# Transformer block: linear attentions, cross-attention and squared-ReLU feed-forward in split fp32

A Trainium2 kernel in Tile, and a series of changes to it. Each change is traced through the code, then its result is given.

The kernel runs one block over 768 tokens of two sequences: two linear attentions, cross-attention, and a feed-forward of two matrix products done as seven block products each. For `mm3` and `accumulate` each fp32 operand is split into a high and a low `F32R` part, and the two add three matmuls per pair into a PSUM bank. PSUM is shared out as the tags `d` and `m` with two banks each, `c` with three and `n` with one. In the feed-forward, `prepare` and `prepare2` split weights and inputs into rotating tiles, and the loops over `jobs` multiply and evacuate. The scheduler orders all engines by the tracked reads and writes of tiles, and a tile receives a slot of its tag only when the slot's earlier tile has been released.

## The inputs

The reference program's inputs, by name, type and shape:

~~~text
x_prompt: float32 [1, 256, 1024]
x_sample: float32 [1, 512, 1024]
mem_prompt: float32 [1, 256, 1024]
mem_sample: float32 [1, 256, 1024]
g_mix_pre: float32 [1, 1024]
w_in: float32 [1, 1024, 3504]
mu_prev: float32 [1, 1952]
mu_next: float32 [1, 1952]
w0_f: float32 [1, 512]
w2_f: float32 [1, 64, 512]
w0_b: float32 [1, 512]
w2_b: float32 [1, 64, 512]
a0_f: float32 [1, 512]
a2_f: float32 [1, 64, 512]
a0_b: float32 [1, 512]
a2_b: float32 [1, 64, 512]
g2: float32 [1, 160, 512]
k_k: float32 [1, 512]
k_a: float32 [1, 512]
r_k: float32 [1, 8, 64]
lnx_w: float32 [1, 512]
lnx_b: float32 [1, 512]
gk2_f: float32 [1, 16, 256]
gkb_f: float32 [1, 256]
gk2_b: float32 [1, 16, 256]
gkb_b: float32 [1, 256]
gla_norm_w: float32 [1, 128]
w_out: float32 [1, 1024, 1024]
g_mix_post: float32 [1, 1024]
g_x_pre: float32 [1, 1024]
g_mem: float32 [1, 1024]
wq_x: float32 [1, 1024, 1024]
wkv_x: float32 [1, 1024, 2048]
wo_x: float32 [1, 1024, 1024]
g_x_post: float32 [1, 1024]
g_ffn_pre: float32 [1, 1024]
w_ff1: float32 [1, 1024, 4096]
w_ff2: float32 [1, 4096, 1024]
g_ffn_post: float32 [1, 1024]
~~~

## The kernel

This version passes the check below. Parts that the changes do not touch are left out, as marked.

~~~python
from contextlib import ExitStack
import concourse.bass as bass
import concourse.tile as tile
from concourse import mybir
from concourse.masks import make_identity
from concourse._compat import with_exitstack
F32 = mybir.dt.float32
F32R = mybir.dt.float32r
AF = mybir.ActivationFunctionType
ALU = mybir.AluOpType
PSUM = bass.MemoryType.PSUM
DRAM = bass.MemoryType.DRAM
PE = mybir.EngineType.PE
P = 128
D = 1024
KD = 8
T = 768
SEQS = ((0, 512), (512, 256))
NCH = 12
RW = 512
R_COLS = 1952
DFF = 4096
WBUFS = 4
BKBUFS = 2
X_SCALE = 256 ** -0.5
E_HALF = 0.6065306597126334
@with_exitstack
def kernel_body(ctx: ExitStack, tc: tile.TileContext, I, y_prompt, y_sample):
# ... lines 29 to 33 left out
    def dma(out, in_):
        return nc.sync.dma_start(out=out, in_=in_)
    def order_after(ins, prev):
        if prev is not None:
            tc.add_manual_dep(
                ins.ins,
                prev.ins.name,
                mybir.DependencyInfo(mybir.DependencyClass.NoSync, mybir.DependencyReason.DATA),
                reason="psum group order",
            )
        return ins
    x_in = (I["x_sample"][0], I["x_prompt"][0])
    y_out = (y_sample[0], y_prompt[0])
    def x_rows(i):
        return x_in[0][i * P:(i + 1) * P, :] if i < 4 else x_in[1][(i - 4) * P:(i - 3) * P, :]
    def y_rows(i):
        return y_out[0][i * P:(i + 1) * P, :] if i < 4 else y_out[1][(i - 4) * P:(i - 3) * P, :]
    cp = ctx.enter_context(tc.tile_pool(name="cp", bufs=1, reuse_waits="tile"))
    hp_cm = tc.tile_pool(name="hp", bufs=1, side="right", reuse_waits="tile")
    hp = hp_cm.__enter__()
    wp_cm = tc.tile_pool(name="wp", bufs=2, reuse_waits="tile")
    wp = wp_cm.__enter__()
    dp = ctx.enter_context(tc.tile_pool(name="dp", bufs=1, space=DRAM))
    ps = ctx.enter_context(tc.tile_pool(name="ps", bufs=1, space=PSUM))
    def psd(name):
        return ps.tile([P, 512], F32, tag="d", bufs=2, name=name)
    def psm(name):
        return ps.tile([P, 512], F32, tag="m", bufs=2, name=name)
    def psc(name):
        return ps.tile([P, 512], F32, tag="c", bufs=3, name=name)
    def psn(name):
        return ps.tile([P, 512], F32, tag="n", bufs=1, name=name)
    turn = [0]
    def pst(name):
        turn[0] += 1
        return (psc, psn)[turn[0] % 2](name)
    psy = psc
    hT_hi = hp.tile([P, KD, T], F32R, tag="hh", name="hT_hi")
    hT_lo = hp.tile([P, KD, T], F32R, tag="hl", name="hT_lo")
    rk_cm = tc.tile_pool(name="rk", bufs=1, reuse_waits="tile")
    rk = rk_cm.__enter__()
    lp_cm = tc.tile_pool(name="lp", bufs=1, reuse_waits="tile")
    lp = lp_cm.__enter__()
    ident = cp.tile([P, P], F32, name="ident")
    make_identity(nc, ident)
    ones_bd = cp.tile([P, P], F32, name="ones_bd")
# ... lines 80 to 82 left out
    neg_half = cp.tile([P, 1], F32, name="neg_half")
    dve.memset(neg_half, -0.5)
    eps_kk = cp.tile([P, 1], F32, name="eps_kk")
    dve.memset(eps_kk, 1e-12)
    eps_gn = cp.tile([P, 1], F32, name="eps_gn")
    dve.memset(eps_gn, 64e-5)
    eps_gla = cp.tile([P, 1], F32, name="eps_gla")
    dve.memset(eps_gla, 1e-5)
    def tri_mask(name, cmps):
        m = cp.tile([P, 2, 64], F32, name=name)
        pool.memset(m, 1.0)
        for d, step in enumerate((1, -1)):
            pool.affine_select(out=m[0:64, d, :], in_=m[0:64, d, :], compare_op=cmps, fill=0.0, base=0,
                               pattern=[[step, 64]], channel_multiplier=-step)
        dma(m[64:128], m[0:64])
        return m
    def bc(ap, n):
        return ap.unsqueeze(1).broadcast_to([ap.shape[0], n, ap.shape[1]])
    def fl(ap):
        return ap.rearrange("p a b -> p (a b)")
    def bl(ap, n):
        return ap.unsqueeze(2).broadcast_to([ap.shape[0], ap.shape[1], n])
    HS = (slice(0, 64), slice(64, 128))
    m_incl = tri_mask("m_incl", ALU.is_ge)
    m_strict = tri_mask("m_strict", ALU.is_gt)
    scan_mask = cp.tile([P, T], mybir.dt.bfloat16, name="scan_mask")
    dve.memset(scan_mask, 1.0)
    dve.memset(scan_mask[:, 0:T:64], 0.0)
    def split(hi, lo, src, lo_eng=None):
        if lo_eng is pool:
            pool.tensor_copy(out=hi, in_=src)
        else:
            act.activation(out=hi, in_=src, func=AF.Copy)
        (lo_eng or pool).tensor_tensor(out=lo, in0=src, in1=hi, op=ALU.subtract)
    nraw = [0]
    def load_split(src, hi, lo, lo_eng=None):
        for c0 in range(0, src.shape[-1], 256):
            cs = slice(c0, min(c0 + 256, src.shape[-1]))
            with tc.high_priority():
                raw = wp.tile([P, 256], F32, tag=("wr", "wh", "wl")[nraw[0] % 3], bufs=WBUFS, name="raw")[:, 0:cs.stop - c0]
                nraw[0] += 1
                dma(raw, src[:, cs])
                split(hi[:, cs], lo[:, cs], raw, lo_eng)
    def load_split2(src, hi, lo, lo_eng=None):
        for c0 in range(0, src.shape[-1], 512):
            cs = slice(c0, min(c0 + 512, src.shape[-1]))
            with tc.high_priority():
                raw = lo[:, cs].bitcast(F32)
                dma(raw, src[:, cs])
                split(hi[:, cs], lo[:, cs], raw, lo_eng)
    def rstd_of(sp, src, eps, n, tag, junk=None):
        if junk is None:
            junk = sp.tile([P, n], F32, tag=tag + "j", bufs=1, name="junk")
        ss = sp.tile([P, 1], F32, tag=tag + "s", bufs=4, name="ss")
        act.activation(out=junk, in_=src, func=AF.Square, accum_out=ss)
        ms = sp.tile([P, 1], F32, tag=tag + "m", bufs=4, name="ms")
        pool.tensor_scalar(out=ms, in0=ss, scalar1=1.0 / n, scalar2=eps, op0=ALU.mult, op1=ALU.add)
        rs = sp.tile([P, 1], F32, tag=tag + "r", bufs=4, name="rs")
        pool.tensor_tensor(out=rs, in0=ms, in1=neg_half, op=ALU.pow)
        return rs
    def gain_row(sp, name, tag="grow"):
        g = sp.tile([P, D], F32, tag=tag, bufs=1, name="grow")
        dma(g, I[name].broadcast_to([P, D]))
        return g
    def pre_norm(sp, xt, tag, g, xn=None, junk=None):
        rs = rstd_of(sp, xt, 1e-6, D, tag, junk)
        if xn is None:
            xn = sp.tile([P, D], F32, tag=tag + "xn", bufs=2, name="xn")
        dve.scalar_tensor_tensor(out=xn, in0=xt, scalar=rs, in1=g, op0=ALU.mult, op1=ALU.mult)
        return xn
    def half_to_channels(xn, half, i, hi, lo, psf=psm):
        ts_ = slice(i * P, (i + 1) * P)
        k0 = half * 4
# ... lines 156 to 162 left out
    def to_channels(xn, i, hi, lo):
        for half in range(2):
            half_to_channels([xn[:, half * 512:half * 512 + 512]], half, i, hi, lo)
    def load_block(parts, m, kd=KD, tag="w", kg=2, bufs=WBUFS, raw_bufs=WBUFS, pool_=None):
        sp = pool_ or wp
        res = []
        for k0 in range(0, kd, kg):
            with tc.high_priority():
                raw = sp.tile([P, kg, m], F32, tag=tag + "r", bufs=raw_bufs, name="wraw")
                for src, c0 in parts:
                    dma(raw[:, :, c0:c0 + src.shape[-1]], src[k0 * P:(k0 + kg) * P, :].rearrange("(k p) c -> p k c", p=P))
                hi = sp.tile([P, kg, m], F32R, tag=tag + "h", bufs=bufs, name="whi")
                lo = sp.tile([P, kg, m], F32R, tag=tag + "l", bufs=bufs, name="wlo")
# ... lines 176 to 178 left out
    def load_into(parts, m, hi, lo):
        his, los = ([t[:, k, :] for t in ts for k in range(t.shape[1])] for ts in (hi, lo))
        n = hi[0].shape[1]
        for k0 in range(0, KD, 2):
            raw = wp.tile([P, 2, m], F32, tag=("wr", "wh", "wl")[nraw[0] % 3], bufs=WBUFS, name="wraw")
# ... lines 184 to 189 left out
    def mm3(out, pairs):
        n = 3 * len(pairs)
        i = 0
        for (ah, al), (bh, bl) in pairs:
            for a, b in ((ah, bh), (ah, bl), (al, bh)):
                pe.matmul(out=out, lhsT=a, rhs=b, start=(i == 0), stop=(i == n - 1))
                i += 1
    def channels_product(w, m, hi, lo, seqs=SEQS, wc0=0):
        res = []
        for c0, n in seqs:
            pd = psd("pd")
            mm3(pd[0:m, 0:n], [((wh[:, wc0:wc0 + m], wl[:, wc0:wc0 + m]),
                                (hi[:, k, c0:c0 + n], lo[:, k, c0:c0 + n])) for k, (wh, wl) in enumerate(w)])
            res.append((c0, n, pd))
        return res
    w_in = I["w_in"][0]
    def w_cols(c0, n):
        return w_in[:, c0:c0 + n]
    SMALL = (
# ... lines 209 to 214 left out
    def x_load(i):
        xts[i] = lp.tile([P, D], F32, tag="lo", bufs=6, name=f"xt{i}")
        dma(xts[i], x_rows(i))
    def x_norm(i):
        to_channels(pre_norm(lp, xts[i], "mn", g_mix), i, hT_hi, hT_lo)
    def small_load(i):
        parts, m = SMALL[i], 48 if i == 3 else P
        if i == 0:
            w = load_into(parts, m, *((lp.tile([P, KD, P], F32R, tag="mx", bufs=2, name="sw"),) for _ in range(2)))
        elif i == 1:
            w = load_into(parts, m, *([lp.tile([P, 4, P], F32R, tag="mt", bufs=4, name="sw") for _ in range(2)]
                                      for _ in range(2)))
        elif i == 2:
            w = load_into(parts, m, *((lp.tile([P, KD, P], F32R, tag="sw", bufs=2, name="sw"),) for _ in range(2)))
        else:
            w = load_into(parts, m, *((lp.tile([P, KD, m], F32R, tag="sw3", bufs=2, name="sw"),) for _ in range(2)))
        small_w.append((w, m, lp.tile([m, T], F32, name=f"small{i}")))
    cv = cp.tile([P, P], F32, name="cv")
    mu0 = cp.tile([P, 16], F32, name="mu0")
    ka1 = cp.tile([P, 4], F32, name="ka1")
    rows = lp.tile([P, P], F32, name="rows")
# ... lines 236 to 238 left out
    def vec_rows(name, src, n):
        col[name] = nrow[0]
        dma(rows[nrow[0]:nrow[0] + n, :], src.rearrange("(b p) -> b p", p=P))
        nrow[0] += n
    def columns(a, b):
        t = psm("cvp")
        pe.transpose(out=t[:, 0:P], in_=rows, identity=ident)
        dve.tensor_copy(out=cv[:, a:b], in_=t[:, a:b])
    def cvc(name, i=0):
        return cv[:, col[name] + i:col[name] + i + 1]
# ... lines 249 to 258 left out
    with tc.high_priority(offset=9000):
        g_row = lp.tile([1, D], F32, tag="mnxn", bufs=2, name="g_row")
# ... lines 261 to 275 left out
    ones_row = lp.tile([1, P], F32, name="ones_row")
    dve.memset(ones_row, 1.0)
    g_mix = lp.tile([P, D], F32, tag="grow", name="g_mix")
# ... lines 279 to 286 left out
    def small_part(i, part):
        w, m, st = small_w[i]
        c0 = (512, 0, 256)[part]
        pd = small_ps[i][:, c0:c0 + 256] if part else psn("pd")[:, 0:256]
        mm3(pd[0:m], [((wh[:, 0:m], wl[:, 0:m]), (hT_hi[:, k, c0:c0 + 256], hT_lo[:, k, c0:c0 + 256]))
                      for k, (wh, wl) in enumerate(w)])
        if part != 1:
            c, n = SEQS[1 - part // 2]
            shift_evac([(c, n, small_ps[i] if part else pd)], 12 + i, lambda c0, n: st[:, c0:c0 + n], m)
# ... lines 296 to 326 left out
    lora = dp.tile([4, 5, P, T], F32, name="lora")
    gz = dp.tile([4, P, T], F32, name="gz")
    mixd = dp.tile([KD, P, T], F32, name="mixd")
    bond = dp.tile([4, P, T], F32, name="bond")
    lds, qds, tds = ([[dp.tile([32, 4, NCH, 32], F32, name=f"{n}{p}{d}") for d in range(2)] for p in range(4)]
                     for n in ("ld", "qd", "td"))
    gqk = dp.tile([4, P, T], F32, name="gqk")
    ggd = dp.tile([4, P, T], F32, name="ggd")
    gvd = dp.tile([T, 512], F32, name="gvd")
    kvk = dp.tile([KD, P, 512], F32, name="kvk")
    kvv = dp.tile([4, P, D], F32, name="kvv")
    mems = (I["mem_sample"][0], I["mem_prompt"][0])
    wkv = I["wkv_x"][0]
    memd = dp.tile([KD, P, 512], F32, name="memd")
    rkvd = dp.tile([4, 3, P, T], F32, name="rkvd")
    BACK = (3, 2, 1, 0, 5, 4)
    bkd, ard, ttd = ([dp.tile([P, 6] + sh, F32, name=f"{x}{p}") for p in range(4)]
                     for x, sh in (("bkd", [4, 2, 64]), ("ard", [4, 128]), ("ttd", [4, 64])))
    vtd = [dp.tile([2, 64, 6, 128], F32, name=f"vtd{p}") for p in range(4)]
# ... lines 346 to 354 left out
    def rk_(tag, shape=None):
        return rk.tile(shape or [P, T], F32, tag=tag, name=tag)
    def rkv_block(p, i, dst):
        c0, mu = ((512, 4), (0, 0), (1024, 8))[i]
        w = load_block([(w_cols(c0 + p * P, P), 0)], P)
        shift_evac(channels_product(w, P, hT_hi, hT_lo), mu + p, dst)
    def rkv_early(p, i):
        ot = hp.tile([P, T], F32, tag="gd", bufs=2, name="gd")
        rkv_block(p, i, lambda c, n: ot[:, c:c + n])
        dma(rkvd[p, i], ot)
        if i == 2:
            vt = tokens_first(ot)
            for h, hs in enumerate(HS):
                for par, ps_ in enumerate(HS):
                    dma(vtd[p][h][:, :, par * 64:par * 64 + 64], vt[ps_, :, hs])
    def tokens_first(ot):
        vt = hp.tile([P, T], F32, tag="gd", bufs=2, name="gd")
# ... lines 372 to 378 left out
    def gla_dense(g, i):
        c0 = (1952, 2208, 2992, 2464)[g] + i * P
        w = load_block([(w_cols(c0, P), 0)], P)
        ot = hp.tile([P, T], F32, tag="gd", bufs=2, name="gd")
# ... lines 383 to 389 left out
    if True:
        w2s = lp.tile([P, RW], F32, name="w2s")
        a2s = lp.tile([P, RW], F32, name="a2s")
        g2a = lp.tile([P, RW], F32, name="g2a")
        g2b = lp.tile([32, RW], F32, name="g2b")
        gk2s = lp.tile([48, 4, P], F32, name="gk2s")
# ... lines 396 to 404 left out
        def halves(name, t, lo_eng=None):
            hi = lp.tile(list(t.shape), F32R, name=f"{name}_hi")
            lo = lp.tile(list(t.shape), F32R, name=f"{name}_lo")
            with tc.high_priority():
                split(hi, lo, t, lo_eng)
            return hi, lo
# ... lines 411 to 422 left out
        with tc.high_priority(offset=3000):
            for p in range(4):
                cs = slice(p * P, (p + 1) * P)
                for kind in (0, 2):
                    ots = [lp.tile([P, T], F32, tag="lo", bufs=6, name="lo_t") for _ in range(2)]
# ... lines 428 to 438 left out
                ots = [lp.tile([P, T], F32, tag="lo", bufs=6, name="lo_t") for _ in range(2)]
# ... lines 440 to 453 left out
        for i in range(4):
            xt = lp.tile([P, D], F32, tag="mx", bufs=2, name="mx")
            dma(xt, mems[i // 2][(i % 2) * P:(i % 2) * P + P, :])
            xn = pre_norm(lp, xt, "mn", g)
            for k0 in range(0, KD, 4):
# ... lines 459 to 461 left out
                ot = lp.tile([P, 4, P], F32, tag="mt", bufs=4, name="mt")
# ... lines 463 to 465 left out
    mp_cm = tc.tile_pool(name="mp", bufs=1, reuse_waits="tile")
    mp = mp_cm.__enter__()
    tts, tdz = [], []
    for d in range(2):
        t = mp.tile([P, NCH, 64], F32, tag=f"tt{d}", name=f"tt{d}")
        pool.memset(t, 0.0)
        tts.append(t)
        tdz.append(mp.tile([P, NCH, 32], F32, name=f"tdz{d}"))
    px = mp.tile([P, NCH, 66], F32, tag="px", name="px")
# ... lines 475 to 477 left out
    snf, sqf, sxf = (mp.tile([P, 32, 32], F32, tag=n, name=n) for n in ("snf", "sqf", "sxf"))
    sn, sq, sx = snf[0:112], sqf[0:112], sxf[0:112]
    stmp = mp.tile([112, 256], F32, name="stmp")
    pool.memset(sn, 0.0)
    def pt_(tag, bufs=1):
        return mp.tile([P, T], F32, tag=tag, bufs=bufs, name=tag)
    def v3(ap, lo=0, hi=P):
        return ap[lo:hi, :].rearrange("p (c t) -> p c t", t=64)
    def head_sums(src, fn, psf=psn, seqs=SEQS):
        for c0, n in seqs:
            pt = psf("hsum")
            pe.matmul(out=pt[:, 0:n], lhsT=ones_bd, rhs=src[:, c0:c0 + n], start=True, stop=True)
            fn(c0, n, pt)
# ... lines 491 to 511 left out
    def pair_tile():
        return mp.tile([P, NCH, 2, 64], F32, tag="bk", bufs=BKBUFS, name="bk")
    def bk_of(pinv, nka, kd):
        b_ = pair_tile()
        dve.tensor_tensor(out=b_[0:64, :, 0, :], in0=v3(nka, 0, 64), in1=v3(pinv, 0, 64), op=ALU.mult)
        pool.tensor_tensor(out=b_[64:128, :, 1, :], in0=v3(nka, 64), in1=v3(pinv, 64), op=ALU.mult)
        dve.tensor_tensor(out=b_[0:64, :, 1, :], in0=v3(kd, 0, 64), in1=v3(pinv, 0, 64), op=ALU.mult)
        pool.tensor_tensor(out=b_[64:128, :, 0, :], in0=v3(kd, 64), in1=v3(pinv, 64), op=ALU.mult)
        return b_
    def ar_of(st, d):
        a_, kk, r_ = pair_tile(), st["kk"], st["r"]
        dve.tensor_tensor(out=a_[0:64, :, 0, :], in0=v3(kk, 0, 64), in1=px_prev[d][0:64], op=ALU.mult)
        pool.tensor_tensor(out=a_[64:128, :, 1, :], in0=v3(kk, 64), in1=px_prev[d][64:128], op=ALU.mult)
        pool.tensor_tensor(out=a_[64:128, :, 0, :], in0=v3(r_, 64), in1=px_at[64:128], op=ALU.mult)
        dve.tensor_tensor(out=a_[0:64, :, 1, :], in0=v3(r_, 0, 64), in1=px_at[0:64], op=ALU.mult)
        return a_
    def lower(st, d, b_, a_):
        lt = mp.tile([P, NCH, 64], F32, tag="lsb", bufs=4, name="lsb")
# ... lines 530 to 539 left out
    def prep(st):
# ... lines 541 to 552 left out
        pcs = st["pcs"] = mp.tile([P, 6, 4], F32, tag="pcs", bufs=4, name="pcs")
# ... lines 554 to 566 left out
    def bonus(st):
        p, kds = st["p"], st["kds"]
        r_, v_ = st["r"], pt_("wb")
        dma(v_, rkvd[p, 2])
        dve.scalar_tensor_tensor(out=kds, in0=kds, scalar=cvc("r_k", p), in1=r_, op0=ALU.mult, op1=ALU.mult)
        head_sums(kds, lambda c0, n, pt: dve.tensor_tensor(
            out=kds[:, c0:c0 + n], in0=pt[:, 0:n], in1=v_[:, c0:c0 + n], op=ALU.mult))
        dma(bond[p], kds)
# ... lines 575 to 604 left out
    def invert(p):
        with tc.high_priority(offset=2000):
            inverses(sts[p])
    def joined(p):
        with tc.high_priority(offset=6000):
            join(sts[p])
# ... lines 611 to 643 left out
    def blocks(bs):
        for g, i in bs:
            gla_dense(g, i) if g < 4 else rkv_early(g - 3, i)
# ... lines 647 to 651 left out
    with tc.tile_pool(name="gp", bufs=1, reuse_waits="tile") as gp:
        ones_f = gp.tile([P, P], F32, name="ones_f")
        dve.memset(ones_f, 1.0)
        arena = gp.tile([P, 13 * T], F32, name="arena")
        def slot_(i, n=1):
            return arena[:, i * T:(i + n) * T]
        def gla_head(h):
# ... lines 659 to 680 left out
            dec = gp.tile([P, NCH], F32, tag="dec", bufs=1, name="dec")
# ... lines 682 to 706 left out
            dsh = gp.tile([P, NCH], F32, tag="dsh", bufs=1, name="dsh")
# ... lines 708 to 746 left out
            for c0, n in SEQS:
                pt = psm("gsum")
                pe.matmul(out=pt[:, 0:n], lhsT=ones_f, rhs=ob[:, c0:c0 + n], start=True, stop=True)
                act.activation(out=ob[:, c0:c0 + n], in_=pt[:, 0:n], func=AF.Ln, bias=eps_gla, scale=1.0 / 128)
            act.activation(out=ob, in_=ob, func=AF.Exp, scale=-0.5)
# ... lines 752 to 775 left out
    def open_places(pool_, gs):
        for g in gs:
            t = pool_.tile([P, 2560], F32, tag=f"pl{g}", name=f"pl{g}")
            places[g] = (t[:, 0:512].rearrange("p (h u x) -> p h u x", h=2, x=64),
                         t[:, 512:1280].rearrange("p (u i x) -> p u i x", u=4, x=64),
                         t[:, 1280:1792].rearrange("p (u h x) -> p u h x", u=4, x=64),
                         t[:, 1792:2304].rearrange("p (u x) -> p u x", x=P),
                         t[:, 2304:2560].rearrange("p (u x) -> p u x", x=64))
    mq1_cm = tc.tile_pool(name="mq1", bufs=1, reuse_waits="tile")
    mq1 = mq1_cm.__enter__()
    open_places(mq1, (0, 4, 1, 5, 2))
    yas = [mq1.tile([P, T], F32, tag="ya0", name="ya0")]
    def bc2(ap):
        return ap.unsqueeze(2).broadcast_to([ap.shape[0], 2, 2, 64])
    def u2(ap):
        return ap.rearrange("p (d c) x -> p d c x", c=2)
    def products(st, g):
        p = st["p"]
        xv, a_, bkt, rbk, tp = places[g]
        b_ = mq1.tile([P, 4, 2, 64], F32, tag="bkg", bufs=3, name="bkg")
        dma(b_, bkd[p][:, g])
        for h, hs in enumerate(HS):
            dma(a_[hs, :, h:h + 2, :].rearrange("p u i x -> p u (i x)"), ard[p][hs, g])
        dma(tp, ttd[p][:, g])
        a, b = g, BACK[g]
        for h in range(2):
            dma(xv[HS[1 - h], h].rearrange("p (d c) x -> p d (c x)", c=2),
                vtd[p][h][:, a:b + 1 if b > a else b - 1 if b else None:b - a])
        sa = psm("sca").rearrange("p (u x) -> p u x", u=4)
        sb = psm("scb").rearrange("p (u x) -> p u x", u=4)
        for u in range(4):
            pe.matmul(out=sa[64:128, u, :], lhsT=b_[0:64, u, 1, :], rhs=fl(a_[0:64, u, 0:2, :]), start=True, stop=True)
            pe.matmul(out=sb[0:64, u, :], lhsT=b_[64:128, u, 0, :], rhs=fl(a_[64:128, u, 1:3, :]), start=True, stop=True)
            pe.matmul(out=sa[0:64, u, 64:128], lhsT=b_[0:64, u, 0, :], rhs=a_[0:64, u, 1, :], start=True, stop=True)
            pe.matmul(out=sb[64:128, u, 0:64], lhsT=b_[64:128, u, 1, :], rhs=a_[64:128, u, 1, :], start=True, stop=True)
        dve.tensor_tensor(out=u2(a_[64:128, :, 0, :]), in0=u2(sa[64:128, :, 0:64]), in1=bc2(m_strict[64:128]), op=ALU.mult)
        dve.tensor_tensor(out=u2(rbk[:, :, 0:64]), in0=u2(sa[:, :, 64:128]), in1=bc2(m_incl), op=ALU.mult)
        dve.tensor_tensor(out=u2(a_[0:64, :, 2, :]), in0=u2(sb[0:64, :, 64:128]), in1=bc2(m_strict[0:64]), op=ALU.mult)
        dve.tensor_tensor(out=u2(rbk[:, :, 64:128]), in0=u2(sb[:, :, 0:64]), in1=bc2(m_incl), op=ALU.mult)
        for h in range(2):
            pt = psm("bktp")[:, 0:256].rearrange("p (c x) -> p c x", c=4)
            for u in range(4):
                pe.transpose(out=pt[:, u, :], in_=fl(b_[HS[h], u]), identity=ident[HS[h], HS[h]])
            act.activation(out=bkt[:, :, h, :], in_=pt, func=AF.Copy)
    def at_step(x, j):
        return places[2 * x + j // 2], (slice(1, 3) if j % 2 else slice(0, 4, 3)), ((1, 2) if j % 2 else (0, 3))
    def step(st, x, j, pc):
        (xv, a_, bkt, rbk, tp), sl, us = at_step(x, j)
        first = x != 1 and j == 0
        nxt = at_step(x, j + 1) if j < 3 else at_step(1, 0) if x == 0 else None
        pcs = st["pcs"][:, 2 * x + j // 2]
        pr, pu, y1, y2 = pc.rearrange("p (i u x) -> i p u x", i=4, u=2)
        rh = mq1.tile([P, 2, 64], F32, tag="rh", bufs=3, name="rh")
        for i, u in enumerate(us):
            for h, hs in enumerate(HS):
                rs = HS[1 - h] if first else slice(0, P)
                mark(pe.matmul(out=pr[hs, i, :], lhsT=a_[rs, u, 2 * h, :], rhs=xv[rs, h, u, :], start=True, stop=True))
        act.activation(out=rh, in_=pr, func=AF.Copy)
        if not first:
            for i, u in enumerate(us):
                for h, hs in enumerate(HS):
                    pe.matmul(out=y1[hs, i, :], lhsT=xv[hs, h, u, :], rhs=a_[hs, u, 1, :], start=True, stop=True)
            if nxt:
                old = mq1.tile([P, 2, 64], F32, tag="old", bufs=3, name="old")
                for h, hs in enumerate(HS):
                    dve.tensor_tensor(out=old[hs], in0=xv[hs, h, sl, :], in1=bl(pcs[hs, sl], 64), op=ALU.mult)
        for i, u in enumerate(us):
            for hs in HS:
                mark(pe.matmul(out=pu[hs, i, :], lhsT=tp[hs, u, :], rhs=rh[hs, i, :], start=True, stop=True))
        for h, hs in enumerate(HS):
            act.activation(out=xv[hs, h, sl, :], in_=pu[hs], func=AF.Copy)
        if nxt:
            for i, u in enumerate(us):
                for h, hs in enumerate(HS):
                    mark(pe.matmul(out=pr[hs, i, :], lhsT=bkt[:, u, h, :], rhs=xv[:, h, u, :], start=True, stop=True))
            t1 = mq1.tile([P, 2, 64], F32, tag="t1", bufs=3, name="t1")
            dve.tensor_tensor(out=t1, in0=pr, in1=bl(pcs[:, sl], 64), op=ALU.mult)
            nx, nsl = nxt[0][0], nxt[1]
            for h, hs in enumerate(HS):
                if first:
                    dve.tensor_copy(out=nx[hs, h, nsl, :], in_=t1[hs])
                else:
                    dve.tensor_tensor(out=nx[hs, h, nsl, :], in0=t1[hs], in1=old[hs], op=ALU.add)
# ... lines 859 to 876 left out
    def finish(st, seqs=SEQS, tiles=None, mixed=None):
        p, pa = st["p"], st["ya"]
        pb, bon, gt = tiles or (mq2.tile([P, T], F32, tag="fb", name="fb"),) * 3
# ... lines 880 to 897 left out
    def memory():
        hi, lo = (mq2.tile([P, KD, 512], F32R, name=n) for n in ("mem_hi", "mem_lo"))
        res = [(hi[:, k, :], lo[:, k, :]) for k in range(KD)]
        for k in range(KD):
            load_split(memd[k], *res[k])
        return res
    def memory_block(mem, b):
# ... lines 905 to 912 left out
        if b >= KD:
            ot = mq2.tile([P, 512], F32, tag="mo", bufs=1, name="mo")
# ... lines 915 to 919 left out
        ot = mq2.tile([P, 512], F32, tag="mo", bufs=1, name="mo")
# ... lines 921 to 928 left out
    def mark(ins):
        gate[0] = ins
    def prods(p, gs):
        if 0 <= p < 4:
            with tc.high_priority(offset=3000):
                for g in gs:
                    products(sts[p], g)
# ... lines 936 to 956 left out
    mq2_cm = tc.tile_pool(name="mq2", bufs=1, reuse_waits="tile")
    mq2 = mq2_cm.__enter__()
    open_places(mq2, (3,))
    yas += [mq2.tile([P, T], F32, name=f"ya{i}") for i in (1, 2)]
# ... lines 961 to 977 left out
    for _ in range(BKBUFS):
        t = mp.tile([P, 2, T], F32R, tag="bk", bufs=BKBUFS, name="mix_bk")
        planes += [t[:, 0, :], t[:, 1, :]]
    planes += [mp.tile([P, T], F32R, tag=t, bufs=4 if t == "lsb" else n, name="mix_" + t)
# ... lines 982 to 984 left out
    mo = [mp.tile([P, T], F32, tag="lsb", bufs=4, name="mo") for _ in range(2)]
    tiles = (mq2.tile([P, T], F32, tag="fb", name="fb"), *mo)
# ... lines 987 to 992 left out
    hp_cm = tc.tile_pool(name="hp2", bufs=1, side="right", reuse_waits="tile")
# ... lines 994 to 998 left out
    for n in ("snf", "sqf"):
        t = mp.tile([P, 2, 512], F32R, tag=n, name="w_" + n)
        planes += [t[:, 0, :], t[:, 1, :]]
    for g in (0, 4, 1, 5):
        t = mq1.tile([P, 5, 512], F32R, tag=f"pl{g}", name=f"w_pl{g}")
        planes += [t[:, i, :] for i in range(5)]
    planes += [mq1.tile([P, 512], F32R, tag="bkg", bufs=3, name="w_bkg") for _ in range(3)]
    t = mq1.tile([P, 5, 512], F32R, tag="pl2", name="w_pl2")
# ... lines 1007 to 1014 left out
    x1d = dp.tile([T, D], F32, name="x1d")
    x2d = dp.tile([T, D], F32, name="x2d")
    def load_half(sp, w, c0, kd=KD, kg=2, bufs=4):
        return load_block([(w[:, c0:c0 + 512], 0)], 512, kd=kd, tag="W", kg=kg, bufs=bufs, raw_bufs=2, pool_=sp)
    def tokens_product(w, hi, lo, i, kd=KD):
        pd = psd("pd")
        ts_ = slice(i * P, (i + 1) * P)
        mm3(pd, [((hi[:, k, ts_], lo[:, k, ts_]), w[k]) for k in range(kd)])
        return pd
    CS = (slice(0, 512), slice(512, D))
    def rstd(sp, ss):
        ms = sp.tile([P, 1], F32, tag="ms2", bufs=2, name="ms2")
        pool.tensor_scalar(out=ms, in0=ss[:, 0:1], scalar1=ss[:, 1:2], scalar2=1e-6, op0=ALU.add, op1=ALU.add)
        rs = sp.tile([P, 1], F32, tag="rs2", bufs=2, name="rs2")
        pool.tensor_tensor(out=rs, in0=ms, in1=neg_half, op=ALU.pow)
        return rs
    def load_rows(sp, w, half, ks):
        res = {}
        for k in ks:
            hi, lo = (sp.tile([P, 512], F32R, name=f"W_{x}{k}{half}") for x in ("hi", "lo"))
            load_split(w[k * P:(k + 1) * P, CS[half]], hi, lo)
            res[k] = hi, lo
        return res
    def out_projection(sp, wt, h, res_rows, rows, g, xd, gp):
        hh = hp.tile([P, KD, T], F32R, tag="hh", name="hT_hi")
        hl = hp.tile([P, KD, T], F32R, tag="hl", name="hT_lo")
        for i in range(6):
# ... lines 1042 to 1045 left out
            ss = sp.tile([P, 2], F32, tag="ss2", bufs=2, name="ss2")
# ... lines 1047 to 1052 left out
            with tc.high_priority():
                rs = rstd(sp, ss)
                ss = sp.tile([P, 2], F32, tag="ss3", bufs=2, name="ss3")
# ... lines 1056 to 1068 left out
    g_post = mp.tile([P, D], F32, tag="sxf", name="g_post")
    dma(g_post, I["g_mix_post"].broadcast_to([P, D]))
    with tc.tile_pool(name="op1", bufs=1, reuse_waits="tile") as op1:
        g_pre = gain_row(op1, "g_x_pre")
        xn = [[op1.tile([P, 512], F32, name="xn")], [t[:, 512:T] for t in mo]]
        mo = [t[:, 0:512] for t in mo]
        def rows():
            return ((rk.tile([P, T], F32, tag="k", name="res0")[:, 0:512], mq1.tile([P, T], F32, tag="ya0", name="res1")[:, 0:512]), mo, xn)
# ... lines 1077 to 1081 left out
    with tc.tile_pool(name="ao", bufs=1, reuse_waits="tile") as ao:
        oh = ao.tile([P, KD, T], F32R, name="oh")
        ol = ao.tile([P, KD, T], F32R, name="ol")
        ap_cm = tc.tile_pool(name="ap", bufs=2, reuse_waits="tile")
        ap = ap_cm.__enter__()
        def queries(h):
            qh = ap.tile([P, 2, T], F32R, tag="qh", name="qh")
            ql = ap.tile([P, 2, T], F32R, tag="ql", name="ql")
# ... lines 1090 to 1098 left out
        for h in range(4):
            (kh, kl), (vh, vl) = [[ap.tile([P] + sh, F32R, tag=t + x, bufs=1, name=t + x) for x in "hl"]
                                  for t, sh in (("k", [2, 512]), ("v", [4, 256]))]
            for i in range(4):
                raw = ap.tile([P, 512], F32, tag="kvr", bufs=2, name="kvr")
# ... lines 1104 to 1115 left out
            for s_, (c0, n) in enumerate(SEQS):
                ms = slice(s_ * 256, s_ * 256 + 256)
                pts = []
                for i in range(c0 // P, (c0 + n) // P):
# ... lines 1120 to 1122 left out
                    mx = ap.tile([P, 1], F32, tag="mx", bufs=4, name="mx")
                    dve.tensor_reduce(out=mx, in_=pm[:, 0:256], axis=mybir.AxisListType.X, op=ALU.max)
                    nm = ap.tile([P, 1], F32, tag="nm", bufs=4, name="nm")
                    pool.tensor_scalar(out=nm, in0=mx, scalar1=-X_SCALE, scalar2=None, op0=ALU.mult)
                    pr = ap.tile([P, 256], F32, tag="pr", bufs=6, name="pr")
                    sm = ap.tile([P, 1], F32, tag="sm", bufs=4, name="sm")
                    act.activation(out=pr, in_=pm[:, 0:256], func=AF.Exp, scale=X_SCALE, bias=nm, accum_out=sm)
                    rc = ap.tile([P, 1], F32, tag="rc", bufs=4, name="rc")
# ... lines 1131 to 1133 left out
                th = ap.tile([P, 2, 512], F32R, tag="th", bufs=1, name="th")
                tl = ap.tile([P, 2, 512], F32R, tag="tl", bufs=1, name="tl")
# ... lines 1136 to 1151 left out
        hb_cm = tc.tile_pool(name="hb", bufs=1, side="right", reuse_waits="tile")
        hb = hb_cm.__enter__()
        blk = [[[hb.tile([P, 4, 384], F32R, name=f"h{x}{j}{l}") for x in "hl"] for l in range(2)] for j in range(2)]
        with tc.tile_pool(name="op2", bufs=1, reuse_waits="tile") as op2:
            wo2 = load_rows(op2, I["wo_x"][0], 1, range(KD))
            def gain_half(name, half, tag):
                g_ = op2.tile([P, 512], F32, tag=tag, name="ghalf")
                dma(g_, I[name][:, CS[half]].broadcast_to([P, 512]))
                return g_
# ... lines 1161 to 1163 left out
            for i in range(6):
# ... lines 1165 to 1167 left out
                ss = op2.tile([P, 2], F32, tag="ss2", bufs=6, name="ss2")
                mo = op2.tile([P, 512], F32, tag="mo0", bufs=6, name="mo0")
# ... lines 1170 to 1175 left out
            for i in range(6):
                ts_ = slice(i * P, (i + 1) * P)
                res = op2.tile([P, D], F32, tag="res", bufs=2, name="res")
                dma(res, x1d[ts_, :])
                mo = mo0[i], op2.tile([P, 512], F32, tag="mo1", bufs=2, name="mo1")
# ... lines 1181 to 1183 left out
                with tc.high_priority():
# ... lines 1185 to 1187 left out
                    ss = op2.tile([P, 2], F32, tag="ss3", bufs=2, name="ss3")
# ... lines 1189 to 1204 left out
    LEFT = ("12", "11", "s1", "s2", "s4", "s3", "22")
    RIGHT = ("21", "11", "t1", "t2", "22", "t3", "t4")
    ud = dp.tile([8, 7, P, T], F32, name="ud")
    with tc.tile_pool(name="f1", bufs=1, reuse_waits="tile") as f1, tc.tile_pool(name="fw", bufs=1, reuse_waits="tile") as fw:
        def sub(out, a, b):
            dve.tensor_tensor(out=out, in0=a, in1=b, op=ALU.subtract)
        def stage_tile(tag, name):
            return f1.tile([P, 2, 384], F32, tag="u" + tag, name=name)
        class Weights:
            count = 0
            def __init__(self, layer, f):
                self.layer, self.f, self.t = layer, f, {}
            def raw(self, ij):
                t = fw.tile([P, 1024], F32, tag=f"w{ij}{self.f % 2}", name=f"w{ij}")
                i, j = int(ij[0]) - 1, int(ij[1]) - 1
                if self.layer == 1:
                    src = I["w_ff1"][0][j * 512:j * 512 + 512, self.f * 512 + i * 256:self.f * 512 + i * 256 + 256]
                else:
                    src = I["w_ff2"][0][self.f * 512 + i * 256:self.f * 512 + i * 256 + 256, j * 512:j * 512 + 512]
                dma(t.rearrange("p (k c) -> p k c", c=src.shape[1]), src.rearrange("(k p) c -> p k c", p=P))
                self.t[ij] = t
            def temp(self, name):
                self.t[name] = fw.tile([P, 1024], F32, tag="w" + ("s1" if name in ("s1", "t3") else "s2"), name="w" + name)
                return self.t[name]
            def get(self, name):
                t = self.t
                if self.layer == 1:
                    if name == "s1":
                        dve.tensor_tensor(out=self.temp("s1"), in0=t["21"], in1=t["22"], op=ALU.add)
                    elif name == "s2":
                        sub(self.temp("s2"), t["s1"], t["11"])
                    elif name == "s4":
                        sub(t["12"], t["12"], t["s2"])
                        t["s4"] = t["12"]
                    elif name == "s3":
                        sub(t["21"], t["11"], t["21"])
                        t["s3"] = t["21"]
                else:
                    if name == "t1":
                        sub(self.temp("t3"), t["22"], t["12"])
                        sub(t["12"], t["12"], t["11"])
                        t["t1"] = t["12"]
                    elif name == "t2":
                        sub(self.temp("t2"), t["22"], t["t1"])
                    elif name == "t4":
                        sub(t["21"], t["21"], t["t2"])
                        t["t4"] = t["21"]
                n = Weights.count % 4
                Weights.count += 1
                hi, lo = (fw.tile([P, 1024], F32R, tag=f"w{x}{n}", name=f"w{x}") for x in "hl")
                split(hi, lo, t[name])
                c = 256 if self.layer == 1 else 512
                return [x.rearrange("p (k c) -> p k c", c=c) for x in (hi, lo)]
        def accumulate(out, pairs, first, last):
            n = 3 * len(pairs)
            i = 0
            for (ah, al), (bh, bl) in pairs:
                for a, b in ((ah, bh), (ah, bl), (al, bh)):
                    pe.matmul(out=out, lhsT=a, rhs=b, start=first and i == 0, stop=last and i == n - 1,
                              skip_group_check=True)
                    i += 1
        bank = [0, 0]
        def psx(name):
            bank[0] += 1
            return (psn, psc, psc, psc)[bank[0] % 4](name)
        def psz(name, n=4):
            bank[1] += 1
            return (psd, psm, psd, psm, psn)[bank[1] % n](name)
        weights = {}
        for f in range(2):
            weights[f] = Weights(1, f)
        for f, ij in ((0, "12"), (0, "11")):
            weights[f].raw(ij)
        jobs = [(0, 0), (0, 1), (1, 0), (1, 1)] + [(f, n) for f in (0, 1) for n in range(2, 7)]
        jobs += [(f, n) for f in range(2, 8) for n in range(7)]
        ready = {}
        def prepare(f, n):
            w = weights.setdefault(f, Weights(1, f))
            for ij in {0: ("12", "11"), 1: ("21", "22")}.get(n, ()):
                if ij not in w.t:
                    w.raw(ij)
            ready[f, n] = w.get(LEFT[n])
        for job in jobs[:3]:
            prepare(*job)
        h = {"11": blk[0][0], "21": blk[1][0], "22": blk[1][1], "t1": blk[0][1]}
        for t in ("t2", "t3", "t4"):
            h[t] = [f1.tile([P, 4, 384], F32R, tag=t + x, name=t + x) for x in "hl"]
        fl32 = {}
        for q in range(2):
            ks = slice(2 * q, 2 * q + 2)
            for ij, (j, l) in {"12": (0, 1), "11": (0, 0), "22": (1, 1), "21": (1, 0)}.items():
                fl32[ij, q] = stage_tile({"12": "a", "11": "b", "22": "c", "21": "d"}[ij] + str(q), "hsum")
        def both(q, ij, j, l):
            ks = slice(2 * q, 2 * q + 2)
            dve.tensor_tensor(out=fl32[ij, q], in0=blk[j][l][0][:, ks, :], in1=blk[j][l][1][:, ks, :], op=ALU.add)
        def halves_of(t, q, src, lo_eng):
            ks = slice(2 * q, 2 * q + 2)
            split(h[t][0][:, ks, :], h[t][1][:, ks, :], src, lo_eng)
        for q in range(2):
            both(q, "11", 0, 0)
# ... lines 1305 to 1319 left out
        for at, (f, n) in enumerate(jobs):
# ... lines 1321 to 1325 left out
            for ct in range(2):
                if n == 1:
                    st["x", ct] = psx("fx")
                if n in (0, 2):
                    st["z", ct] = psz("fz")
                pd = st["z" if n in (0, 2, 4) else "x", ct][:, 0:384]
                cs = slice(ct * P, ct * P + P)
                accumulate(pd, [((wh[:, k, cs], wl[:, k, cs]), (bh[:, k, :], bl[:, k, :])) for k in range(4)],
                           n < 3, n in (0, 4, 6))
                with tc.high_priority():
                    if n in (0, 2, 3):
                        if ct == 0:
                            st[n] = stage_tile("k" + "0 12"[n], "keep")
                        act.activation(out=st[n][:, ct, :], in_=pd, func=AF.Copy)
                    elif n == 6:
                        if ct == 0:
                            st["21"] = stage_tile("d0", "u21")
                        act.activation(out=st["21"][:, ct, :], in_=pd, func=AF.Relu)
                    else:
                        ij, tag, other = {1: ("11", ("a0", "e0")[f % 2], 0), 4: ("12", "b0", 3), 5: ("22", "c0", 2)}[n]
                        if ct == 0:
                            st[ij] = stage_tile(tag, "u" + ij)
                        dve.tensor_tensor(out=st[ij][:, ct, :], in0=pd, in1=st[other][:, ct, :], op=ALU.add)
            if n in (1, 4, 5):
                u = st[{1: "11", 4: "12", 5: "22"}[n]]
                act.activation(out=u, in_=u, func=AF.Relu)
                act.activation(out=u, in_=u, func=AF.Square)
            if n == 1:
                dma(ud[f, 1], fl(u))
            elif n == 5:
                dma(ud[f, 6], fl(u))
                s1, s2 = stage_tile("a1", "us1"), stage_tile("b1", "us2")
                pool.tensor_tensor(out=s1, in0=st["12"], in1=u, op=ALU.add)
                dma(ud[f, 2], fl(s1))
                sub(s2, s1, st["11"])
                dma(ud[f, 3], fl(s2))
                sub(st["12"], st["11"], st["12"])
                dma(ud[f, 5], fl(st["12"]))
                st["s2"] = s2
            elif n == 6:
                u = st["21"]
                act.activation(out=u, in_=u, func=AF.Square)
                dma(ud[f, 0], fl(u))
                s4 = stage_tile("c1", "us4")
                sub(s4, u, st["s2"])
                dma(ud[f, 4], fl(s4))
        hb_cm.__exit__(None, None, None)
        with tc.tile_pool(name="us", bufs=1, side="right", reuse_waits="tile") as us:
            acc = [f1.tile([P, D], F32, tag=t, name="acc") for t in ("t2h", "t2l", "t3h", "t3l", "t4h", "t4l")]
            g = us.tile([P, D], F32, name="grow")
            jobs = [(c, n, s_) for c in range(4) for n in range(7) for s_ in (2 * c, 2 * c + 1)]
            weights = {}
            def prepare2(c, n, s_):
                w = weights.setdefault(s_, Weights(2, s_))
                for ij in {0: ("21", "11"), 1: ("12", "22")}.get(n, ()):
                    w.raw(ij)
                u = us.tile([P, T], F32, tag="ur", bufs=3, name="ur")
                dma(u, ud[s_, n])
                uh, ul = (us.tile([P, T], F32R, tag="u" + x, bufs=4, name="u" + x) for x in "hl")
                split(uh, ul, u, dve)
                ready[s_, n] = [x.rearrange("p (k t) -> p k t", k=2) for x in (uh, ul)], w.get(RIGHT[n])
            TO = ((0, 0, True), (0, 0, False), (3, 1, True), (0, 1, True), (0, 1, False), (3, 1, False), (3, 0, True))
            sums = {}
            def final(i, half):
                o = acc[i][:, CS[half]]
                if i not in sums:
                    res = us.tile([P, D], F32, tag="res", bufs=2, name="res")
                    dma(res, x2d[i * P:(i + 1) * P, :])
                    sums[i] = us.tile([P, 2], F32, tag="ss2", bufs=6, name="ss2"), res
                ss, res = sums[i]
                junk = us.tile([P, 512], F32, tag="junk", name="junk")
# ... lines 1397 to 1406 left out
            dma(g, I["g_ffn_post"].broadcast_to([P, D]))
            banks = {}
            for at, (c, n, s_) in enumerate(jobs):
                if at + 3 < len(jobs):
                    prepare2(*jobs[at + 3])
                (uh, ul), (wh, wl) = ready.pop((s_, n))
                for t in range(3):
                    if s_ % 2 == 0 and n == 1:
                        banks["x", t] = psc("gx")
                    if s_ % 2 == 0 and n in (0, 2):
                        banks["z", t] = psz("gz", 5)
                    pd = banks["z" if n in (0, 2, 4) else "x", t]
                    tk = slice(t * P, t * P + P)
                    accumulate(pd, [((uh[:, k, tk], ul[:, k, tk]), (wh[:, k, :], wl[:, k, :])) for k in range(2)],
                               n < 3 and s_ % 2 == 0, n in (0, 4, 6) and s_ % 2 == 1)
                    if s_ % 2:
# ... lines 1423 to 1432 left out
_INS = [
# ... lines 1434 to 1438 left out
_OUTS = [(1, 256, 1024), (1, 512, 1024)]
def kernel(**inputs):
# ... lines 1441 to 1445 left out
    for name in _INS:
        a = np.ascontiguousarray(inputs[name])
        arrays[f"in_{name}_dram"] = a
        aps[name] = nc.dram_tensor(f"in_{name}_dram", a.shape, mybir.dt.from_np(a.dtype), kind="ExternalInput").ap()
    outs = [nc.dram_tensor(f"out_{i}_dram", shape, F32, kind="ExternalOutput").ap() for i, shape in enumerate(_OUTS)]
    with tile.TileContext(nc, schedule_with_timeline_sim=True) as tc:
        kernel_body(tc, aps, outs[0], outs[1])
    r = run_bass_kernel_spmd(nc, [arrays], core_ids=[0])
    return tuple(r.results[0][f"out_{i}_dram"] for i in range(len(_OUTS)))
~~~

## The check

Each version is built for the chip and then run in the instruction-level simulator with its race detector on. The run must end, and the outputs must be finite and agree with the reference within bounds. A version can fail by a data race (a PSUM bank conflict among them), a semaphore race, a deadlock, NaN or inf, wrong values, a read of memory that it has not written, or a refusal by the build. The simulator fills memory that was never written with NaN and refuses most reads of bytes that still belong to an earlier tile. Tile gives a tile its slot at its first write; tiles of one tag take their slots in the order in which the code first writes them, while other ready work may be reordered; a deadlock over slots is found when the kernel is built.

## Change 1, to the kernel above

~~~diff
--- before.py
+++ after.py
@@ -1382,7 +1382,7 @@
                 u = us.tile([P, T], F32, tag="ur", bufs=3, name="ur")
                 dma(u, ud[s_, n])
                 uh, ul = (us.tile([P, T], F32R, tag="u" + x, bufs=4, name="u" + x) for x in "hl")
-                split(uh, ul, u, dve)
+                split(uh, ul, u, lo_eng=None)
                 ready[s_, n] = [x.rearrange("p (k t) -> p k t", k=2) for x in (uh, ul)], w.get(RIGHT[n])
             TO = ((0, 0, True), (0, 0, False), (3, 1, True), (0, 1, True), (0, 1, False), (3, 1, False), (3, 0, True))
             sums = {}
@@ -1414,7 +1414,7 @@
                     if s_ % 2 == 0 and n == 1:
                         banks["x", t] = psc("gx")
                     if s_ % 2 == 0 and n in (0, 2):
-                        banks["z", t] = psz("gz", 5)
+                        banks["z", t] = psz("gz")
                     pd = banks["z" if n in (0, 2, 4) else "x", t]
                     tk = slice(t * P, t * P + P)
                     accumulate(pd, [((uh[:, k, tk], ul[:, k, tk]), (wh[:, k, :], wl[:, k, :])) for k in range(2)],
~~~

The change moves the low-part subtraction for `uh` and `ul` in `prepare2` from the vector engine to GpSimd, and lets the second layer's `psz` rotate over `psd` and `psm` alone, without `psn`. Two things are to be checked: whether every `gz` bank is evacuated before a later `gz` tile needs its slot, and whether each `ul` is complete before the matmuls of `accumulate` read it.

With `n=4`, `(psd, psm, psd, psm, psn)[bank[1] % n]` alternates between tags `m` and `d`, two slots each. The first layer makes 8 × 2 × 2 = 32 `fz` calls, so the first `gz` is call 33 and takes `m`. Each `c` then takes `m`, `d`, `m` at `n` 0 and `d`, `m`, `d` at `n` 2. The first four `gz` calls follow `fz` banks of `f` 7, which the second layer does not reach. After them the tile two places back in a tag always belongs to a `t` whose `banks["z", t]` has already been rebound: `t` 1 at `n` 2 reuses the slot of `t` 0 at `n` 0, and `t` 1 of the next `c` that of `t` 0 at `n` 2. A rebound bank is out of reach of later lines, so each slot wait looks only at earlier code and no circle forms.

With `lo_eng=None`, `split` writes `uh` on the scalar engine and `ul` on `pool`. `u`, `uh` and `ul` lie in SBUF, which GpSimd reaches. The matmuls wait on the subtraction's semaphore; the Trainium skill (GPSIMD Engine Reference) says completion means all eight cores have finished and their writes have landed. `prepare2` runs three jobs ahead, so four live jobs match `bufs=4`.

Verdict: it passes the check.

Result: the version passed the check.

## Change 2, to the kernel above

~~~diff
--- before.py
+++ after.py
@@ -794,8 +794,9 @@
         xv, a_, bkt, rbk, tp = places[g]
         b_ = mq1.tile([P, 4, 2, 64], F32, tag="bkg", bufs=3, name="bkg")
         dma(b_, bkd[p][:, g])
-        for h, hs in enumerate(HS):
-            dma(a_[hs, :, h:h + 2, :].rearrange("p u i x -> p u (i x)"), ard[p][hs, g])
+        dma(a_[HS[0], :, 0:2, :].rearrange("p u i x -> p u (i x)"), ard[p][HS[0], g])
+        for i in range(2):
+            dma(a_[HS[1], :, 2 - i, :], ard[p][HS[1], g, :, i * 64:i * 64 + 64])
         dma(tp, ttd[p][:, g])
         a, b = g, BACK[g]
         for h in range(2):
@@ -805,9 +806,9 @@
         sb = psm("scb").rearrange("p (u x) -> p u x", u=4)
         for u in range(4):
             pe.matmul(out=sa[64:128, u, :], lhsT=b_[0:64, u, 1, :], rhs=fl(a_[0:64, u, 0:2, :]), start=True, stop=True)
-            pe.matmul(out=sb[0:64, u, :], lhsT=b_[64:128, u, 0, :], rhs=fl(a_[64:128, u, 1:3, :]), start=True, stop=True)
+            pe.matmul(out=sb[0:64, u, :], lhsT=b_[64:128, u, 1, :], rhs=fl(a_[64:128, u, 1:3, :]), start=True, stop=True)
             pe.matmul(out=sa[0:64, u, 64:128], lhsT=b_[0:64, u, 0, :], rhs=a_[0:64, u, 1, :], start=True, stop=True)
-            pe.matmul(out=sb[64:128, u, 0:64], lhsT=b_[64:128, u, 1, :], rhs=a_[64:128, u, 1, :], start=True, stop=True)
+            pe.matmul(out=sb[64:128, u, 0:64], lhsT=b_[64:128, u, 0, :], rhs=a_[64:128, u, 1, :], start=True, stop=True)
         dve.tensor_tensor(out=u2(a_[64:128, :, 0, :]), in0=u2(sa[64:128, :, 0:64]), in1=bc2(m_strict[64:128]), op=ALU.mult)
         dve.tensor_tensor(out=u2(rbk[:, :, 0:64]), in0=u2(sa[:, :, 64:128]), in1=bc2(m_incl), op=ALU.mult)
         dve.tensor_tensor(out=u2(a_[0:64, :, 2, :]), in0=u2(sb[0:64, :, 64:128]), in1=bc2(m_strict[0:64]), op=ALU.mult)
@@ -1382,7 +1383,7 @@
                 u = us.tile([P, T], F32, tag="ur", bufs=3, name="ur")
                 dma(u, ud[s_, n])
                 uh, ul = (us.tile([P, T], F32R, tag="u" + x, bufs=4, name="u" + x) for x in "hl")
-                split(uh, ul, u, dve)
+                split(uh, ul, u, lo_eng=None)
                 ready[s_, n] = [x.rearrange("p (k t) -> p k t", k=2) for x in (uh, ul)], w.get(RIGHT[n])
             TO = ((0, 0, True), (0, 0, False), (3, 1, True), (0, 1, True), (0, 1, False), (3, 1, False), (3, 0, True))
             sums = {}
~~~

The change reverses the order in which `products` loads the two upper-half blocks of `ard` into `a_`, swaps the `b_` blocks in both `sb` matmuls, and moves `ul` to GpSimd. Two things are to be checked: whether those `sb` matmuls pair the factors that `bk_of` and `ar_of` stored, and whether `a_[hs, u, 1, :]` holds what `step` needs for `y1` on both halves.

`bk_of` writes `nka` products into block 0 of the lower half and block 1 of the upper half, and `kd` products into the other two. `ar_of` writes `kk`, `r` in the lower half and `r`, `kk` in the upper. The new load sends columns 0 to 63 of the upper `ard`, the `r` block, to `a_` block 2, and the `kk` block to block 1. The first `sb` matmul now multiplies `b_[64:128, u, 1, :]`, which is `nka`, by `kk` and `r`. Its columns 64 to 127 hold `nka`·`r`, yet they take `m_strict` and go to `a_[0:64, :, 2, :]`, where `kd`·`kk` belongs. The second gives `kd`·`kk` where `rbk` needs `nka`·`r`.

In `step`, `y1` reads `a_[hs, u, 1, :]` for both halves. The lower half holds `r` there, the upper half now holds `kk`, so the second head's output is read out with the wrong factor. Where `first` is false, `pr` likewise takes upper block 2 through `a_[rs, u, 2 * h, :]` and meets `r` in place of `kk`.

Moving `ul` to `pool` keeps the same subtraction under tracked dependencies. The upper-half products are finite and ordered, but they are other quantities, so the outputs are wrong.

Verdict: it gives wrong values.

Result: the version gave wrong values.

~~~text
output 0 (1, 256, 1024): relative error 4.133e-01 (under 2e-2 is asked for); farthest at (0, 233, 848): 3.9979424476623535 for -0.16382741928100586
output 1 (1, 512, 1024): relative error 4.010e-01 (under 2e-2 is asked for); farthest at (0, 54, 395): 0.6649776697158813 for 4.758886814117432
~~~

## Change 3, to the kernel above

~~~diff
--- before.py
+++ after.py
@@ -1342,7 +1342,7 @@
                             st["21"] = stage_tile("d0", "u21")
                         act.activation(out=st["21"][:, ct, :], in_=pd, func=AF.Relu)
                     else:
-                        ij, tag, other = {1: ("11", ("a0", "e0")[f % 2], 0), 4: ("12", "b0", 3), 5: ("22", "c0", 2)}[n]
+                        ij, tag, other = {1: ("11", "a0", 0), 4: ("12", "b0", 3), 5: ("22", "c0", 2)}[n]
                         if ct == 0:
                             st[ij] = stage_tile(tag, "u" + ij)
                         dve.tensor_tensor(out=st[ij][:, ct, :], in0=pd, in1=st[other][:, ct, :], op=ALU.add)
@@ -1382,7 +1382,7 @@
                 u = us.tile([P, T], F32, tag="ur", bufs=3, name="ur")
                 dma(u, ud[s_, n])
                 uh, ul = (us.tile([P, T], F32R, tag="u" + x, bufs=4, name="u" + x) for x in "hl")
-                split(uh, ul, u, dve)
+                split(uh, ul, u, lo_eng=None)
                 ready[s_, n] = [x.rearrange("p (k t) -> p k t", k=2) for x in (uh, ul)], w.get(RIGHT[n])
             TO = ((0, 0, True), (0, 0, False), (3, 1, True), (0, 1, True), (0, 1, False), (3, 1, False), (3, 0, True))
             sums = {}
~~~

The change puts `st["11"]` of every `f` under tag `a0`, where odd `f` used `e0`, and moves the `ul` subtraction in `prepare2` to GpSimd. Two things are to be checked: whether the `a0` tile of `f` 0 can reach its last reads at `n == 5` while `f` 1 waits for that slot, and whether each `ul` is complete before `accumulate` reads it.

`jobs` begins (0,0), (0,1), (1,0), (1,1) and then runs (0,2) to (0,6). `f` 0 writes its `a0` tile at (0,1) and reads it last in the two `sub` calls at (0,5), while `f` 1 first writes `a0` at (1,1). That add has to wait, and with it the Relu, the Square and the store to `ud[1, 1]`. The matmuls of (1,1) do not wait: the four `fx` banks are three of `c` and one of `n`, so its weight tiles are released.

Until (0,5), `f` 0 needs `fz` calls 5 and 6, tags `m` and `d`, whose earlier banks the Copies at `n` 0 empty, and the stage tags `k1`, `k2`, `b0`, `c0`, `a1` and `b1`. Of the stage tags and PSUM banks `f` 1 holds only `k0` and its `fx` banks, none of them on this list, and its raw weights lie in tags that end in 1, which `f` 0 does not use. So `f` 0 reaches both `sub` calls and releases `a0`.

`split` with `lo_eng=None` writes `uh` on the scalar engine, then `pool` reads `u` and `uh` and writes `ul`, all in SBUF. The matmuls in `accumulate` read `ul` as a tracked operand, so they wait for that subtraction to complete. Four slots each cover a job and the three prepared ahead.

Verdict: it passes the check.

Result: the version passed the check.

## Change 4, on top of change 3

~~~diff
--- before.py
+++ after.py
@@ -1342,7 +1342,7 @@
                             st["21"] = stage_tile("d0", "u21")
                         act.activation(out=st["21"][:, ct, :], in_=pd, func=AF.Relu)
                     else:
-                        ij, tag, other = {1: ("11", "a0", 0), 4: ("12", "b0", 3), 5: ("22", "c0", 2)}[n]
+                        ij, tag, other = {1: ("11", ("a0", "d1")[f % 2], 0), 4: ("12", "b0", 3), 5: ("22", "c0", 2)}[n]
                         if ct == 0:
                             st[ij] = stage_tile(tag, "u" + ij)
                         dve.tensor_tensor(out=st[ij][:, ct, :], in0=pd, in1=st[other][:, ct, :], op=ALU.add)
@@ -1355,7 +1355,7 @@
             elif n == 5:
                 dma(ud[f, 6], fl(u))
                 s1, s2 = stage_tile("a1", "us1"), stage_tile("b1", "us2")
-                pool.tensor_tensor(out=s1, in0=st["12"], in1=u, op=ALU.add)
+                dve.tensor_tensor(out=s1, in0=st["12"], in1=u, op=ALU.add)
                 dma(ud[f, 2], fl(s1))
                 sub(s2, s1, st["11"])
                 dma(ud[f, 3], fl(s2))
~~~

The change gives `st["11"]` of odd `f` the tag `d1`, which the `hsum` tiles also use, and computes `s1` on the vector engine instead of GpSimd. Two things are to be checked: whether `fl32["21", 1]` has had its last read when `st["11"]` of `f` 1 takes `d1`, and whether `s1` is complete before `sub` and the store to `ud[f, 2]` read it.

`stage_tile` makes `fl32["21", 1]` under tag `d1` with one slot, of the same [P, 2, 384] shape as `st["11"]`. The slot passes on only when every access to the sum has finished, so the add at job (1,1) cannot overwrite it early. A circle would need a reader of the sum to wait for `st["11"]` of `f` 1. The sums are built from `blk` and serve the right operands in `h`, which all eight `f` share; `st["11"]` is an output of a product of those operands. The reads therefore finish without it. Afterwards `f` 1 reads its tile last at (1,5), before `f` 3 first writes `d1` at (3,1).

`s1` is now written by `dve`, and `sub` reads it on the same engine. The Trainium skill (VectorE: DVE Perf Modes) says the drain between two such instructions does not make this read safe and a semaphore does. The tracked dependency on the tile supplies that wait, and another one to the store to `ud[f, 2]`. The later `sub(st["12"], st["11"], st["12"])` is ordered behind the add's read of `st["12"]`. Both inputs of the add start at partition 0.

Verdict: it passes the check.

Result: the version passed the check.
